# A change to a kernel

A Trainium2 kernel in raw Bass. Each change is traced through the code before it is run; then its result is given, and at the end why.

## The inputs

From the reference program:

~~~python
D_MODEL = 1024
BATCH = 1
SEQ = 256
DEPTH = 2
N_META = 16
N_A_LAYERS = DEPTH // 2
N_B_LAYERS = DEPTH - N_A_LAYERS
N_HEADS = 8
HEAD_DIM = D_MODEL // N_HEADS
N_KV_HEADS = 2
GROUP = N_HEADS // N_KV_HEADS
ROPE_THETA = 500000.0
IDX_HEADS = 4
IDX_DIM = 64
INDEX_TOPK = 256
Q_BLOCK = 128
PEER_HEADS = 8
PEER_QUERY_DIM = 256
PEER_HALF = PEER_QUERY_DIM // 2
N_KEYS = 128
N_EXPERTS = N_KEYS * N_KEYS
PEER_TOPK = 16
PEER_CHUNK = 128
RMS_EPS = 1e-6
A_Q = N_HEADS * HEAD_DIM
A_K = N_KV_HEADS * HEAD_DIM
A_V = N_KV_HEADS * HEAD_DIM
A_QI = IDX_HEADS * IDX_DIM
A_KI = IDX_DIM
A_WI = IDX_HEADS
A_COLS = A_Q + A_K + A_V + A_QI + A_KI + A_WI
A_SPLITS = [A_Q, A_Q + A_K, A_Q + A_K + A_V, A_Q + A_K + A_V + A_QI, A_Q + A_K + A_V + A_QI + A_KI]
kernel_name = "yoco_dsa_stickbreak_peer_meta"
_drawn_inputs = setup_inputs
def setup_inputs(seed: int = 0) -> dict:
    key = jax.random.key(seed)
    ks = jax.random.split(key, 20)
    f32 = jnp.float32
    hd = N_HEADS * HEAD_DIM
    def nrm(k, shape, scale):
        return jax.random.normal(k, shape, f32) * scale
    def gain(k, shape):
        return 1.0 + 0.02 * jax.random.normal(k, shape, f32)
    return {
        "x": nrm(ks[0], (BATCH, SEQ, D_MODEL), 1.0),
        "meta_tokens": nrm(ks[1], (N_META, D_MODEL), 1.0),
        "a_norm": gain(ks[2], (N_A_LAYERS, D_MODEL)),
        "a_w_in": nrm(ks[3], (N_A_LAYERS, D_MODEL, A_COLS), D_MODEL ** -0.5),
        "a_q_norm": gain(ks[4], (N_A_LAYERS, HEAD_DIM)),
        "a_k_norm": gain(ks[5], (N_A_LAYERS, HEAD_DIM)),
        "a_w_o": nrm(ks[6], (N_A_LAYERS, hd, D_MODEL), hd ** -0.5),
        "kv_norm": gain(ks[7], (D_MODEL,)),
        "kv_w": nrm(ks[8], (D_MODEL, 2 * N_KV_HEADS * HEAD_DIM), D_MODEL ** -0.5),
        "b_norm": gain(ks[9], (N_B_LAYERS, D_MODEL)),
        "b_w_q": nrm(ks[10], (N_B_LAYERS, D_MODEL, hd), D_MODEL ** -0.5),
        "b_w_o": nrm(ks[11], (N_B_LAYERS, hd, D_MODEL), hd ** -0.5),
        "ffn_norm": gain(ks[12], (DEPTH, D_MODEL)),
        "peer_w_q": nrm(ks[13], (DEPTH, D_MODEL, PEER_HEADS * PEER_QUERY_DIM), D_MODEL ** -0.5),
        "peer_subkeys": nrm(ks[14], (DEPTH, 2, N_KEYS, PEER_HALF), PEER_HALF ** -0.5),
        "peer_u": nrm(ks[15], (DEPTH, N_EXPERTS, D_MODEL), D_MODEL ** -0.5),
        "peer_v": nrm(ks[16], (DEPTH, N_EXPERTS, D_MODEL), 0.1),
    }
def setup_inputs(seed=0):
    import zlib
    import numpy as np
    out = dict(_drawn_inputs(seed))
    spreads = {}
    factors = {'a_q_norm': 8.0, 'a_k_norm': 8.0, 'kv_norm': 4.544, 'b_norm': 8.0, 'ffn_norm': 5.525}
    for name, (base, spread) in spreads.items():
        noise = np.random.default_rng([zlib.crc32(name.encode()), seed]).standard_normal(out[name].shape)
        drawn = base * np.exp(spread * noise) if base else spread * noise
        out[name] = __import__('jax').numpy.asarray(drawn.astype(out[name].dtype))
    for name, factor in factors.items():
        out[name] = (out[name] * factor).astype(out[name].dtype)
    return out
~~~

## The kernel

This version passes the check below. Parts that the changes do not touch are left out, as marked.

~~~python
from contextlib import ExitStack
import concourse.bass as bass
from concourse import mybir
F32 = mybir.dt.float32
U32 = mybir.dt.uint32
ALU = mybir.AluOpType
ACT = mybir.ActivationFunctionType
AX = mybir.AxisListType
P = 128
D = 1024
KC = D // P
META = 16
TILES = 3
NT = [META, P, P]
OFF = [0, META, META + P]
T = META + 2 * P
KEYS = [META, META + P, T]
HEADS = 8
KV = 2
GROUP = HEADS // KV
IDX_HEADS = 4
TOPK = 64
Q_COLS = HEADS * 128
# ... lines 24 to 26 left out
SEL = 16
# ... lines 28 to 30 left out
EPS = 1e-6
NEG = -1.0e30
MASKED = -3.0e38
TAKEN = -3.4e38
TAKEN_BELOW = -3.2e38
WB = 6
RING = 8
LAG = 13
TAIL = (9, 11, 13, 15)
XC = META + P
class Chain:
    def __init__(self, eng, sem):
        self.eng, self.sem, self.n = eng, sem, 0
# ... lines 44 to 48 left out
    def do(self, ins):
        self.mark(ins)
        self.need()
def build(nc, x, meta, a_norm, a_w_in, a_q_norm, a_k_norm, a_w_o, kv_norm, kv_w, b_norm, b_w_q, b_w_o,
# ... lines 53 to 55 left out
    with ExitStack() as ctx:
        def sb(name, cols, dt=F32, rows=P):
            return ctx.enter_context(nc.sbuf_tensor(name, [rows, cols], dt))
        def sem(name):
            return ctx.enter_context(nc.semaphore(name))
        bank = ctx.enter_context(nc.psum_tensor("banks", [P, 8, 512], F32))
        arena = sb("arena", 16 * D)
        ring = arena[:, :].rearrange("p (k d) -> p k d", d=D)
        w_r = arena[:, 0:KC * (A_COLS - Q_COLS)].rearrange("p (c n) -> p c n", n=A_COLS - Q_COLS)
# ... lines 65 to 70 stand in the diff
        xT = x1_t[:, :].rearrange("p (c n) -> p c n", n=XC)
# ... lines 72 to 74 left out
        QT = qt_t[:, :].rearrange("p (s m n) -> p s m n", s=2, n=XC)
        qm_t = sb("meta_queries_T", 2 * P)
        QM = qm_t[:, :].rearrange("p (c m) -> p c m", c=2)
        s_t = sb("scores", 9 * 2 * P)
        S0 = s_t[:, :].rearrange("p (h k) -> p h k", k=2 * P)
        xr_t = sb("x_rows", TILES * D)
        XR = xr_t[:, :].rearrange("p (i d) -> p i d", d=D)
        dg_t = sb("diagonals", 16 * P)
        DG = dg_t[:, :].rearrange("p (k m) -> p k m", m=P)
# ... lines 84 to 88 left out
        SC, WK = e_t[:, 0:T], e_t[:, T:2 * T]
        R4 = r_t.rearrange("p (h k) -> p h k", k=T)
# ... lines 91 to 97 left out
        oT = [a[:, :].rearrange("p (h n) -> p h n", h=HEADS) for a in o_t]
# ... lines 99 to 107 stand in the diff
        V = V_t[:, :].rearrange("p (i d) -> p i d", d=256)
# ... lines 109 to 114 left out
        WI = WI_t[:, :].rearrange("p (i h) -> p i h", i=TILES)
        BIAS = sb("bias", T)
        BIAS0 = sb("bias_T0", META)
        LATER = sb("later", T + 1)
# ... lines 119 to 126 left out
        skT = skT_t[:, :].rearrange("p (m k) -> p m k", k=P)
        ident = sb("ident", P)
        ones = sb("ones", 1)
        iota16 = sb("iota16", SEL)
        XS = sb("select_tokens", P)
        XSEL = sb("tokens_of_rows", META)
# ... lines 133 to 139 left out
        pick = sb("pick", SEL, U32)
# ... lines 141 to 146 left out
        GE = sb("gate_exp", SEL)
        GS = sb("gate_sum", 2)
        GA = [sb(f"gates{p}", SEL) for p in range(4)]
        DOT = [sb(f"dots{p}", SEL) for p in range(2)]
# ... lines 151 to 154 left out
        RT = sb("roots", 11)
# ... lines 156 to 161 stand in the diff
        s_small = sem("s_small")
        s_rope = sem("s_rope")
# ... lines 164 to 169 stand in the diff
        s_constp = sem("s_constp")
# ... lines 171 to 175 left out
        s_rstd = sem("s_rstd")
        s_xh = sem("s_xh")
        s_xhT = sem("s_xhT")
        s_xT = sem("s_xT")
        s_proj = sem("s_proj")
        s_pj = sem("s_pj")
        s_pjd = sem("s_pjd")
        s_hms = sem("s_hms")
        s_hroot = sem("s_hroot")
        s_roped = sem("s_roped")
        s_qkT = sem("s_qkT")
        s_qk = sem("s_qk")
        s_ix = sem("s_ix")
        s_qkd = sem("s_qkd")
        s_idx = sem("s_idx")
        s_relu = sem("s_relu")
# ... lines 192 to 200 left out
        s_PTd = sem("s_PTd")
        s_pv = sem("s_pv")
        s_oT = sem("s_oT")
        s_wo = sem("s_wo")
        s_res = sem("s_res")
# ... lines 206 to 209 left out
        s_S = sem("s_S")
# ... lines 211 to 222 left out
        NORM = {("a", 1): 0, ("a", 0): 1, ("a", 2): 2, ("f0", 1): 3, ("f0", 0): 4, ("f0", 2): 5,
                ("b", 0): 6, ("b", 1): 7, ("f1", 1): 8, ("b", 2): 9, ("f1", 2): 10}
        XTC = [2, 4, 6, 8, 10, 12, 14, 18, 20, 24, 26]
        GAIN = {"a": 0, "kv": 1, "b": 2, "f0": 3, "f1": 4}
        PARTS = {p: n + 1 for n, p in enumerate(((1, "x"), (0, "x"), (0, "k"), (1, "k"), (1, "qa"), (1, "qb"),
                                                 (2, "x"), (2, "k"), (2, "q"), (0, "q")))}
        EVICTED = {p: n + 1 for n, p in enumerate(((1, "x"), (0, "x"), (1, "qa"), (1, "qb"), (2, "x"), (2, "q"), (0, "q")))}
# ... lines 230 to 233 left out
        WITH_Q = {(1, "qa"): 1, (1, "qb"): 2, (2, "q"): 3, (0, "q"): 4}
        KEPT = {"x": 1, "k": 2, (2, "x"): 3, (2, "k"): 4}
        ATT = {(0, 1): 0, (0, 0): 1, (0, 2): 2, (1, 1): 3, (1, 2): 4}
        STEPS = {(0, 1): 0, (0, 2): 24, (1, 1): 48, (1, 2): 84}
# ... lines 238 to 242 left out
        EVENTS = {}
# ... lines 244 to 247 left out
        SCORES = {}
        for _l, _i, _n in ((0, 1, 4), (0, 2, 4), (0, 0, 1), (1, 1, 4), (1, 2, 4)):
# ... lines 250 to 256 stand in the diff
            return 2 - 2 * g + j if (l, i) == (0, 1) else (0, 4, 5)[j]
# ... lines 258 to 264 left out
        def weights_at(l, i, g):
            return XH[:, :].rearrange("p (j m) -> p j m", m=512) if (l, i, g) == (0, 1, 1) else PT
# ... lines 267 to 271 left out
        def first_block(l, i, kind):
            at = {"wo": 0, "pq": 8} if l == 0 else {"kv": 0, "bq": 4, "wo": 12, "pq": 20}
            return STEPS[l, i] + at[kind]
        GROUPS = ([(0, 1, j) for j in range(8)] + [(0, 0, 0)] + [(0, 2, j) for j in range(8)] +
                  [(1, 1, j) for j in range(8)] + [(1, 2, j) for j in range(8)])
        NG = len(GROUPS)
        ROUTE_STEPS = 9
# ... lines 279 to 285 stand in the diff
            return [(k, name, l, i, g) for k, name in zip(slots, ("logits", "soft_a", "soft_b", "turn", "turned", "pv"))] + \
                ([(slots[2] + 1, "soft_c", l, i, g), (slots[2] + 2, "soft_d", l, i, g)] if l else [])
        def norm_work(k, kind, i):
            return [(k, "norm", kind, i), (k + 1, "xhT", kind, i), (k + 2, "xT", kind, i)]
        def blocks_work(name, what, blocks, slots):
# ... lines 291 to 301 stand in the diff
                    norm_work(70, "f0", 0) + [(71, "xrow0"), (72, "xrow", 0, 0)] +
                    norm_work(72, "f0", 2) + [(74, "xrow", 0, 2)] +
                    blocks_work(*pq, range(16), (75, 77, 79, 81, 83, 84, 86, 88, 90, 92, 94, 96, 98, 100, 102, 104)) +
                    [(84, "scores", 0, 2, 0), (91, "scores", 0, 2, 1), (98, "scores", 0, 2, 2), (106, "scores", 0, 2, 3),
                     (106, "scores", 0, 0, 0)])
        def attention_b(i):
            wo, pq = ("wo", (1, i)), ("pq", (1, i))
            return ((norm_work(18, "b", 0) if i == 1 else []) + norm_work(20 if i == 1 else 19, "b", i) +
                    blocks_work("kv", (i,), range(0, 4), (24, 26, 28, 30)) +
# ... lines 311 to 327 left out
        def _(sp):
# ... lines 329 to 351 left out
            for b, (kind, m) in enumerate(STREAM):
                if b >= WB:
                    sp.wait_ge(s_wbu, b - WB + 1)
                if b == STEPS[1, 1]:
# ... lines 356 to 362 stand in the diff
            sp.wait_ge(s_out, 32)
        @block.gpsimd
        def _(pool):
# ... lines 366 to 390 left out
            def u_rows_of(n, k):
                if k == 0:
                    pool.wait_ge(s_ids, n + 1)
                    if n == 0:
                        pool.wait_ge(s_proj, PARTS[2, "k"])
                if 16 * n + k >= RING:
# ... lines 397 to 404 stand in the diff
            for s in range(16 * NG + LAG):
# ... lines 406 to 410 left out
        def _(act):
            c = Chain(act, s_actc)
            A = act.activation
            def norm(kind, i):
# ... lines 415 to 428 left out
                act.wait_ge(s_rstd, k + 1)
                A(XH[:n, :], hx[:n, i, :], ACT.Copy, scale=RS[:n, k:k + 1]).then_inc(s_xh, 1)
            def project(i, part):
# ... lines 432 to 438 stand in the diff
                    for h in range(4):
# ... lines 440 to 445 left out
                ins.then_inc(s_pj, 1)
# ... lines 447 to 453 stand in the diff
                if part in ("qa", "qb"):
                    src = bank[:, 4 if part == "qa" else 5, :].rearrange("p (h n) -> p h n", n=n)
# ... lines 456 to 459 left out
            def select(i):
                n, keys = NT[i], KEYS[i]
                act.wait_ge(s_idx, i)
                if i == 1:
                    src = bank[:n, 0:2, :].rearrange("p b (t k) -> p t b k", k=256)[:, :, :, :keys]
                    A(R4[:n, :, :keys].rearrange("p (t b) k -> p t b k", b=2), src, ACT.Relu, scale=IDX_SCALE).then_inc(s_relu, 1)
                else:
                    A(R4[:n, 0:3, :keys], bank[:n, 0:3, :keys], ACT.Relu, scale=IDX_SCALE)
                    A(R4[:n, 3, :keys], bank[:n, 6, :keys], ACT.Relu, scale=IDX_SCALE).then_inc(s_relu, 1)
            def soft(l, i, g):
                n, keys, t = NT[i], KEYS[i], ATT[l, i]
                u = 2 * t + g
                act.wait_ge(s_e1, u + 1)
                if l == 0:
                    z = logits_at(l, i, g)[:n, :, :keys]
                    A(z, z, ACT.Exp).then_inc(s_e2, 1)
                else:
                    c.do(A(E4[:n, :, :keys], E4[:n, :, :keys], ACT.Exp, scale=-1.0))
                    A(E4[:n, :, :keys], E4[:n, :, :keys], ACT.Ln, bias=1.0).then_inc(s_e2, 1)
            def soft_d(l, i, g):
                n, keys, u = NT[i], KEYS[i], 2 * ATT[l, i] + g
                act.wait_ge(s_e3, u - 6 + 1)
                A(L[:n, :, :keys], L[:n, :, :keys], ACT.Exp).then_inc(s_probb, 1)
            def turned(l, i, g):
# ... lines 484 to 489 stand in the diff
                A(oT[i][:, GROUP * g:GROUP * (g + 1), :],
                  bank[:, pv_bank(l, i, g), :GROUP * n].rearrange("p (h n) -> p h n", n=n), ACT.Copy).then_inc(s_oT, 1)
            def pq(l, i, m):
                if m % 4 < 3:
                    return
                q, e, se = m // 4, EVENTS[l, i, "pq", m // 4], SCORES[l, i, m // 4]
                w = XC if (l, i) == (0, 2) else P
                b = 2 + 2 * (e % 2)
# ... lines 498 to 503 stand in the diff
                A(QT[:, q % 2, :, 0:w].rearrange("p (b m) n -> p b m n", b=2), src, ACT.Copy).then_inc(s_ev, 1)
            def scores(l, i, q):
                se = SCORES[l, i, q]
                act.wait_ge(s_s, se + 1)
                if i == 0:
                    A(S0[:, 8, :], bank[:, 0, 0:2 * P], ACT.Copy).then_inc(s_S, 1)
                    return
# ... lines 511 to 517 stand in the diff
                e = EVENTS[1, i, "kv", 0]
                act.wait_ge(s_wbu, first_block(1, i, "kv") + 4)
# ... lines 520 to 524 left out
            def bq(i, m):
                if m % 4 < 3:
                    return
                e = EVENTS[1, i, "bq", m // 4]
# ... lines 529 to 535 stand in the diff
            project(1, "x")
# ... lines 537 to 542 left out
            qk(1, "qa")
# ... lines 544 to 559 stand in the diff
            def gelu(n, half):
                a = slice(8 * half, 8 * half + 8)
                act.wait_ge(s_dots, 16 * n + 8 * half + 8)
# ... lines 563 to 565 left out
            def diagonals(n, half):
                act.wait_ge(s_act, 2 * n + half + 1)
                w, own = (P, ident) if GROUPS[n][1] else (META, XSEL)
                for k in range(8 * half, 8 * half + 8):
# ... lines 570 to 582 stand in the diff
# ... lines 583 to 597 left out
        def _(dve):
# ... lines 599 to 654 left out
            def project(i):
                n, b = NT[i], PBANK[i, "k"]
                dve.wait_ge(s_proj, PARTS[i, "k"])
                dve.tensor_copy(PJ[i, "k"][:n, 8:10, :], bank[:n, b, 0:256].rearrange("p (b d) -> p b d", d=P))
                dve.tensor_copy(V[:n, i, :], bank[:n, b, 256:512]).then_inc(s_pjd, 1)
            def index(i):
                n, pj, a = NT[i], PJ[i, "x"], 0 if i else 4
                dve.wait_ge(s_pj, EVICTED[i, "x"])
# ... lines 663 to 669 stand in the diff
                if part == "k":
                    dve.wait_ge(s_pjd, COPIED[i])
# ... lines 672 to 693 stand in the diff
                dve.tensor_copy(qiT[i][:, :, :], bank[:, b, 0:256].rearrange("p (h n) -> p h n", n=P))
                if i == 1:
                    dve.tensor_copy(kiT[:, 0:META], bank[:, b, 384:400])
# ... lines 697 to 722 stand in the diff
                    dve.wait_ge(s_PTp, u + 1)
                    for j in range(i):
                        kn = NT[j]
                        ins = dve.tensor_copy(weights_at(l, i, g)[:kn, j, :GROUP * n], bank[:kn, turn_bank(l, i, g, j), :GROUP * n])
                    ins.then_inc(s_PTd, 1)
# ... lines 728 to 771 left out
            def res(l, i, m):
# ... lines 773 to 775 left out
# ... lines 776 to 782 stand in the diff
                norm("a", i)
# ... lines 784 to 796 left out
            k_out(1)
# ... lines 798 to 825 stand in the diff
                elif p == 1:
# ... lines 827 to 879 left out
            def fin(n):
                l, i = ENDS[n]
                dve.wait_ge(s_vused, 16 * n + 16 - (len(TAIL) if n == NG - 1 else 0))
# ... lines 883 to 888 stand in the diff
                    slot = k % RING
                    dve.wait_ge(s_ld[slot], 16 * (2 * n + k // RING + 1))
# ... lines 891 to 911 left out
        def _(pe):
            mm = pe.matmul
            def put(dst, src):
                return pe.transpose(dst, src, ident[:src.shape[0], :src.shape[0]])
# ... lines 916 to 918 left out
            for m in range(4):
                ins = put(bank[:, 1, P * m:P * m + P], sk_rows[:, m, :])
# ... lines 921 to 933 stand in the diff
                src, o = (xT, META) if i == 1 else (xT2, META if i else 0)
                if chunks[0] == 0:
# ... lines 936 to 938 left out
                    elif part in ("qa", "qb"):
                        pe.wait_ge(s_relu, 1)
# ... lines 941 to 950 stand in the diff
                    if cc % 4 == 0 and (i, part) in ((1, "x"), (0, "k"), (1, "qa"), (1, "qb")):
                        pe.wait_ge(s_win[2 * ("x", "k", "qa", "qb").index(part) + cc // 4], 16)
                    cols = [(0, 512), (512, 1024)] if part == "q" else [(1792, 1856)] if (i, part) == (0, "x") else [PCOLS[part]]
# ... lines 954 to 959 stand in the diff
                pe.wait_ge(s_ix, INDEXED[0 if i == 1 else 2])
                b = 2 if i == 1 else 6
                if i == 2:
                    pe.wait_ge(s_pjd, COPIED[0])
                for m in range(3):
                    ins = put(bank[:, b, P * m:P * m + P], PJ[i, "x"][:, 12 + m, :])
                if i == 1:
                    ins = put(bank[:, b, 384:400], PJ[0, "x"][:META, 14, :])
# ... lines 968 to 975 stand in the diff
                        a = 256 + META * m
                        ins = put(bank[:, b, a:a + META], PJ[0, "k"][:META, 8 + m, :])
                ins.then_inc(s_qkT, 1)
# ... lines 979 to 986 stand in the diff
                for h in range(h0, h1):
# ... lines 988 to 995 stand in the diff
                for h in range(IDX_HEADS):
                    r = slice(64 * (h % 2), 64 * (h % 2) + 64)
                    dst = bank[:n, h % 2, 256 * (h // 2):256 * (h // 2) + keys] if i == 1 else bank[:n, (0, 1, 2, 6)[h], :keys]
                    ins = mm(dst, qiT[i][r, h // 2, :], kiT[r, :keys], start=True, stop=True)
                ins.then_inc(s_idx, 1)
            def logits(l, i, g):
                n, keys = NT[i], KEYS[i]
                if (l, i) == (0, 1):
                    pe.wait_ge(s_qk, WITH_Q[1, "qb" if g else "qa"])
                    if g == 0:
                        pe.wait_ge(s_pjd, COPIED[1])
# ... lines 1007 to 1012 stand in the diff
                for h in range(GROUP):
                    ins = mm(logit_banks(l, i, g)[:, h, :], qT[i][:, GROUP * g + h, :], kT[:, g, :keys], start=True, stop=True)
                ins.then_inc(s_logit, 1)
            def turn(l, i, g):
                n, u = NT[i], 2 * ATT[l, i] + g
                if l == 0:
                    pe.wait_ge(s_prob, u + 1)
                else:
                    pe.wait_ge(s_probb, u - 6 + 1)
                for j in range(i + 1):
                    for h in range(GROUP):
                        ins = put(bank[:, turn_bank(l, i, g, j), h * n:h * n + n],
                                  logits_at(l, i, g)[:n, h, OFF[j]:OFF[j] + P])
                ins.then_inc(s_PTp, 1)
            def pv(l, i, g):
                n, u = NT[i], 2 * ATT[l, i] + g
                pe.wait_ge(s_PT, u + 1)
                if i:
                    pe.wait_ge(s_PTd, PTD[l, i] + g + 1)
                for j in range(i + 1):
                    kn = NT[j]
# ... lines 1034 to 1040 stand in the diff
            def two_banks(e):
                if e >= 2:
                    pe.wait_ge(s_ev, e - 1)
                return 2 + 2 * (e % 2)
# ... lines 1045 to 1050 stand in the diff
                    pe.wait_ge(s_res, WO_CHUNK[l, i] + 1)
# ... lines 1052 to 1061 left out
            def pq(l, i, m):
                o, w = (0, META + P) if (l, i) == (0, 2) else (META, P)
# ... lines 1064 to 1071 stand in the diff
                        a = w * (q % 2)
                        ins = mm(bank[:, to + q // 2, a:a + w], ws[:, k, P * q:P * q + P], xT[:, cc, o:o + w],
                                 start=cc == 0 and q % 2 == 0, stop=cc == KC - 1, skip_group_check=True)
                ins.then_inc(s_wbu, 1)
            def scores(l, i, q):
# ... lines 1077 to 1087 stand in the diff
                    ins = mm(bank[:, m, :], XS[:META, :], XH[:META, 512 * m:512 * m + 512], start=True, stop=True)
                ins.then_inc(s_xr0, 1)
            def kv(i, m):
# ... lines 1091 to 1132 left out
            project(1, "qb", range(4, 8))
# ... lines 1134 to 1164 stand in the diff
                w, slot = (P if i else META), RING + k % RING
# ... lines 1166 to 1188 left out
    cols = []
# ... lines 1190 to 1193 left out
    return np.ascontiguousarray(np.concatenate(cols, axis=1).astype(np.float32))
# ... lines 1195 to 1209 left out
~~~

## The check

Each version is built for the chip and then run in the instruction-level simulator with its race detector on. The run must end, and the outputs must be finite and agree with the reference within bounds. A version can fail by a data race, a semaphore race, a deadlock, NaN or inf, wrong values, a read of memory that it has not written, or a refusal by the build. The simulator fills memory that was never written with NaN and refuses most reads of bytes that still belong to an earlier tile. The race detector takes semaphore waits and drains, with what follows from them, as order. Queue order serves between TensorE's matmuls and transposes, except in the row-tile case below; on another engine it does not order a compute instruction's write after an earlier compute instruction's read, whatever the distance. It also counts as data races, when nothing orders them, two engines on one PSUM bank and 32-partition quadrant, reads included; two matmuls from different row tiles of one tiling mode into one bank and quadrant; and two Pool instructions in which different Q7 cores both read or both write the same 16 partitions, the cores being counted from each operand's start partition. A wait on an engine's compute instruction covers its earlier compute instructions. Most reads of SBUF or PSUM bytes last written under another tensor's name are refused, padding included.

## Change 1, to the kernel above

~~~diff
--- before.py
+++ after.py
@@ -65,6 +65,7 @@
         w_q = arena[:, 8 * D:8 * D + KC * Q_COLS].rearrange("p (c n) -> p c n", n=Q_COLS)
         wb_t = sb("weight_blocks", WB * D)
         wb = wb_t[:, :].rearrange("p (s c n) -> p s c n", s=WB, n=512)
+        wb1 = wb_t[:, :].rearrange("p (s c n) -> p s c n", s=WB, n=256)
         hx_t = sb("residual", TILES * D)
         hx = hx_t[:, :].rearrange("p (i d) -> p i d", d=D)
         x1_t = sb("x_norm_T", KC * XC)
@@ -99,9 +100,9 @@
         oT = [oT[0], oT[1], oT[1]]
         PJ = {1: s_t[:, 0:1920], 0: xr_t[:, 0:1920], 2: re_t[:, 256:2176]}
         PJ = {(i, part): a for i, a in PJ.items() for part in ("x", "k", "qa", "qb")}
-        PJ[0, "q"], PJ[2, "q"] = xr_t[:, 0:Q_COLS], xr_t[:, 2 * D:2 * D + Q_COLS]
+        PJ[0, "q"], PJ[2, "q"], PJ[2, "k"] = xr_t[:, 0:Q_COLS], xr_t[:, 2 * D:2 * D + Q_COLS], s_t[:, D:D + 1280]
         PJ = {k: a.rearrange("p (b d) -> p b d", d=P) for k, a in PJ.items()}
-        JUNK, TMPX = DG[:, 0:8, :], dg_t[:, D:D + 160]
+        JUNK, JUNKQ, TMPX = DG[:, 0:8, :], DG[:, 8:16, :], dg_t[:, D:D + 160]
         XH = sb("x_norm", D)
         grow = sb("ffn_gain_row", D)
         V_t = sb("values", TILES * 256)
@@ -156,6 +157,7 @@
         RS = sb("rstd", 11)
         nt_ = sb("newton", 1)
         hs = sb("head_sums", 40)
+        hs0 = sb("head_sums0", 40)
         red = sb("reductions", 24)
         m8 = sb("max8", 8)
         s_x = [sem(f"s_x{i}") for i in range(TILES)]
@@ -164,6 +166,10 @@
         s_win = [sem(f"s_win{c}") for c in range(8)]
         s_wb = [sem(f"s_wb{k}") for k in range(WB)]
         s_wbu = sem("s_wbu")
+        s_wqu = sem("s_wqu")
+        s_h0 = sem("s_h0")
+        s_h0s = sem("s_h0s")
+        s_h0S = sem("s_h0S")
         s_ev = sem("s_ev")
         s_grow = sem("s_grow")
         s_const = sem("s_const")
@@ -250,7 +256,7 @@
             for _q in range(_n):
                 SCORES[_l, _i, _q] = len(SCORES)
         WO_CHUNK = {(0, 1): 0, (0, 2): 2, (1, 1): 4, (1, 2): 6}
-        PBANK = {(1, "x"): 3, (0, "x"): 7, (0, "k"): 6, (1, "k"): 2, (1, "qa"): 0, (1, "qb"): 1, (2, "x"): 7, (2, "k"): 6,
+        PBANK = {(1, "x"): 3, (0, "x"): 7, (0, "k"): 6, (1, "k"): 2, (1, "qa"): 0, (1, "qb"): 1, (2, "x"): 7, (2, "k"): 7,
                  (2, "q"): 6, (0, "q"): 6}
         PCOLS = {"x": (1536, A_COLS), "k": (1024, 1536), "qa": (0, 512), "qb": (512, 1024)}
         def turn_bank(l, i, g, j):
@@ -279,7 +285,7 @@
         ROUTE_AT = {}
         for _m in range(1, NG):
             for _p in range(ROUTE_STEPS):
-                _at = max(16 * (_m - 1) - 3, 0) + _p
+                _at = (15 if _m == 2 else max(16 * (_m - 1) - 3, 0)) + _p
                 ROUTE_AT.setdefault(divmod(_at, 16), []).append((_m, _p))
         ENDS = {7: (0, 1), 8: (0, 0), 16: (0, 2), 24: (1, 1), 32: (1, 2)}
         def half_work(l, i, g, slots):
@@ -291,11 +297,14 @@
             return [(k, name, *what, m) for m, k in zip(blocks, slots, strict=True)]
         def attention_a():
             wo, pq = ("wo", (0, 2)), ("pq", (0, 2))
-            return (blocks_work("pq", (0, 1), range(8, 16), (9, 10, 11, 12, 13, 14, 15, 16)) +
-                    [(12, "scores", 0, 1, 2), (16, "scores", 0, 1, 3)] +
-                    [(17, "qk", 2, "q"), (18, "qkT", 2, "q"), (19, "qk_out", 2, "q"),
-                     (20, "qk", 0, "q"), (21, "qkT", 0, "q"), (22, "qk_out", 0, "q")] +
+            return ([(2, "pj", 2, "q"), (9, "pj", 0, "q")] +
+                    [(k, "pick", 2, range(r, r + 1)) for k, r in zip((9, 10, 11, 12), range(4, 8))] +
+                    blocks_work("pq", (0, 1), range(4, 8), (10, 11, 12, 13)) + [(14, "scores", 0, 1, 1)] +
+                    [(15, "qk_a", 2, "q"), (15, "qk", 2, "q"), (17, "qk_b", 2, "q"), (18, "qkT", 2, "q"), (18, "qk_out", 2, "q"),
+                     (17, "qk_a", 0, "q"), (17, "qk", 0, "q"), (19, "qk_b", 0, "q"), (20, "qkT", 0, "q"), (20, "qk_out", 0, "q")] +
+                    blocks_work("pq", (0, 1), range(8, 12), (15, 17, 19, 21)) + [(23, "scores", 0, 1, 2)] +
                     half_work(0, 0, 0, (24, 24, 24, 25, 25, 26)) + half_work(0, 0, 1, (27, 27, 27, 28, 28, 29)) +
+                    blocks_work("pq", (0, 1), range(12, 16), (24, 26, 28, 29)) + [(30, "scores", 0, 1, 3)] +
                     half_work(0, 2, 0, (31, 31, 33, 35, 37, 38)) + half_work(0, 2, 1, (40, 40, 42, 44, 46, 47)) +
                     blocks_work(*wo, range(0, 4), (48, 51, 53, 56)) + [(58, "res", 0, 2, 0)] +
                     blocks_work(*wo, range(4, 8), (59, 61, 64, 67)) + [(69, "res", 0, 2, 1)] +
@@ -356,7 +365,11 @@
                     sp.wait_ge(s_xr, 3)
                     sp.dma_start(grow[:, :], ffn_norm[1:2].broadcast_to([P, D])).then_inc(s_grow, 16)
                 at, cols = 2 * (m % 4), 512 * (m // 4)
-                sp.dma_start(wb[:, b % WB, :, :], rows[kind][:, at:at + 2, cols:cols + 512]).then_inc(s_wb[b % WB], 16)
+                if STEPS[0, 1] + 8 <= b < STEPS[0, 1] + 12:
+                    at, cols = 4 * (m % 2), 256 * (m // 2)
+                    sp.dma_start(wb1[:, b % WB, :, :], rows[kind][:, at:at + 4, cols:cols + 256]).then_inc(s_wb[b % WB], 16)
+                else:
+                    sp.dma_start(wb[:, b % WB, :, :], rows[kind][:, at:at + 2, cols:cols + 512]).then_inc(s_wb[b % WB], 16)
             for i in (1, 2):
                 sp.wait_ge(s_fin, FIN[1, i])
                 sp.dma_start(out[0, (i - 1) * P:i * P, :], hx[:, i, :]).then_inc(s_out, 16)
@@ -397,8 +410,11 @@
                     pool.wait_ge(s_dots, 16 * n + k + 1 - RING)
                 gather(u_rows, IDS[n % 4], k, k % RING)
             def v_rows_of(n, k):
-                if n == 0 and k == 0:
-                    pool.wait_ge(s_proj, PARTS[0, "q"])
+                if n == 0 and k < RING:
+                    if k < RING - 1:
+                        pool.wait_ge(s_wqu, k + 1)
+                    else:
+                        pool.wait_ge(s_proj, PARTS[0, "q"])
                 if 16 * n + k >= RING:
                     pool.wait_ge(s_vused, 16 * n + k + 1 - RING)
                 gather(v_rows, IDS[n % 4], k, RING + k % RING)
@@ -432,7 +448,14 @@
                 n, b, pj = NT[i], PBANK[i, part], PJ[i, part]
                 act.wait_ge(s_proj, PARTS[i, part])
                 if part == "q":
-                    ins = A(pj[:n, 0:8, :], bank[:n, b:b + 2, :].rearrange("p b (h d) -> p (b h) d", d=P), ACT.Copy)
+                    src, own = bank[:n, b:b + 2, :].rearrange("p b (h d) -> p (b h) d", d=P), hs if i else hs0
+                    A(pj[:n, 0:8, :], src, ACT.Copy)
+                    for h in range(8):
+                        ins = A(JUNKQ[:n, h, :], src[:, h, :], ACT.Square, accum_out=own[:n, h:h + 1])
+                elif part == "k":
+                    A(pj[:n, 8:10, :], bank[:n, b, 0:256].rearrange("p (h d) -> p h d", d=P), ACT.Copy)
+                    A(V[:n, i, :], bank[:n, b, 256:512], ACT.Copy).then_inc(s_pjd, 1)
+                    return
                 elif part != "x":
                     h0 = HEAD_RANGE[part][0]
                     A(pj[:n, h0:h0 + 4, :], bank[:n, b, :].rearrange("p (h d) -> p h d", d=P), ACT.Copy)
@@ -447,7 +470,8 @@
             def qk(i, part):
                 n, h0, h1 = NT[i], *HEAD_RANGE[part]
                 act.wait_ge(s_hms, NORMED[i, part])
-                A(hs[:n, 20 + h0:20 + h1], hs[:n, h0:h1], ACT.Sqrt).then_inc(s_hroot, 1)
+                own = hs0 if (i, part) == (0, "q") else hs
+                A(own[:n, 20 + h0:20 + h1], own[:n, h0:h1], ACT.Sqrt).then_inc(s_hroot, 1)
             def qk_out(i, part):
                 n, (h0, h1) = NT[i], HEAD_RANGE[part]
                 act.wait_ge(s_qkT, TURNED[i, part])
@@ -484,6 +508,8 @@
                 n, u = NT[i], 2 * ATT[l, i] + g
                 act.wait_ge(s_PTp, u + 1)
                 A(weights_at(l, i, g)[:n, i, :GROUP * n], bank[:n, turn_bank(l, i, g, i), :GROUP * n], ACT.Copy).then_inc(s_PT, 1)
+                if (l, i, g) == (0, 1, 0):
+                    A(weights_at(l, i, g)[:META, 0, :GROUP * n], bank[:META, turn_bank(l, i, g, 0), :GROUP * n], ACT.Copy).then_inc(s_PTd, 1)
             def pv(l, i, g):
                 n, u = NT[i], 2 * ATT[l, i] + g
                 act.wait_ge(s_pv, u + 1)
@@ -498,6 +524,9 @@
                 act.wait_ge(s_wbu, first_block(l, i, "pq") + m + 1)
                 if se:
                     act.wait_ge(s_s, se - 1)
+                if (l, i, q) == (0, 1, 0):
+                    A(QT[:, 0, 2:4, 0:P], bank[:, b + 1, 0:2 * P].rearrange("p (m n) -> p m n", n=P), ACT.Copy).then_inc(s_ev, 1)
+                    return
                 src = bank[:, b:b + 2, 0:2 * w].rearrange("p b (m n) -> p b m n", n=w)
                 if w == XC:
                     A(QM[:, :, :].rearrange("p c (h t) -> p h c t", t=META)[:, 2 * q:2 * q + 2], src[:, :, :, 0:META], ACT.Copy)
@@ -511,7 +540,19 @@
                 if (l, i) != (0, 1):
                     prev = {(0, 2): 0, (1, 1): 9, (1, 2): 17}[l, i]
                     act.wait_ge(s_ids, prev + 2 * q + 2)
+                if (l, i) == (0, 1):
+                    act.wait_ge(s_rstd, NORM["f0", 1] + 1)
+                    h, root = 1 if q == 0 else 0, RS[:, NORM["f0", 1]:NORM["f0", 1] + 1]
+                    A(S0[:, 2 * q + h:2 * q + 2, :], bank[:, q % 2, 2 * P * h:].rearrange("p (h k) -> p h k", k=2 * P), ACT.Copy,
+                      scale=root).then_inc(s_S, 1)
+                    return
                 A(S0[:, 2 * q:2 * q + 2, :], bank[:, q % 2, :].rearrange("p (h k) -> p h k", h=2), ACT.Copy).then_inc(s_S, 1)
+            def first_head():
+                act.wait_ge(s_wbu, first_block(0, 1, "pq") + 2)
+                A(QT[:, 0, 0:2, 0:P], bank[:, 2, 0:2 * P].rearrange("p (m n) -> p m n", n=P), ACT.Copy).then_inc(s_h0, 1)
+                act.wait_ge(s_h0s, 1)
+                act.wait_ge(s_rstd, NORM["f0", 1] + 1)
+                A(S0[:, 0, :], bank[:, 1, 0:2 * P], ACT.Copy, scale=RS[:, NORM["f0", 1]:NORM["f0", 1] + 1]).then_inc(s_h0S, 1)
             def kv(i, m):
                 if m < 3:
                     return
@@ -529,7 +570,7 @@
                 act.wait_ge(s_wbu, first_block(1, i, "bq") + m + 1)
                 A(qT[i][:, m - 3:m + 1, :], bank[:, 2 + 2 * (e % 2), :].rearrange("p (h n) -> p h n", n=P), ACT.Copy).then_inc(s_ev, 1)
             gap = {"norm": norm, "qk": qk, "qk_out": qk_out, "soft_a": soft, "soft_d": soft_d, "turned": turned,
-                   "pv": pv, "pq": pq, "scores": scores, "kv": kv, "bq": bq}
+                   "pv": pv, "pq": pq, "scores": scores, "kv": kv, "bq": bq, "pj": project}
             act.wait_ge(s_const, 2)
             norm("a", 1)
             norm("a", 0)
@@ -544,16 +585,17 @@
             project(1, "qb")
             qk_out(1, "qa")
             qk(1, "qb")
+            A(GE[:, 0:1], ones[:, 0:1], ACT.Exp)
+            project(2, "x")
             qk_out(1, "qb")
-            for g in range(2):
-                soft(0, 1, g)
-            project(2, "x")
-            for g in range(2):
-                turned(0, 1, g)
-                pv(0, 1, g)
+            soft(0, 1, 0)
+            turned(0, 1, 0)
+            soft(0, 1, 1)
+            pv(0, 1, 0)
+            turned(0, 1, 1)
+            pv(0, 1, 1)
             select(2)
             norm("f0", 1)
-            qk(2, "k")
             def gate_exp(m):
                 act.wait_ge(s_best, m + 1)
                 A(GE[:, :], best[:, :], ACT.Exp, bias=nb0[:, :], accum_out=GS[:, 0:1]).then_inc(s_gexp, 1)
@@ -570,13 +612,12 @@
                     if n and k % 4 == 0:
                         act.wait_ge(s_vused, 16 * (n - 1) + k + 4)
                     A(DG[:, k, :w], own[:, :], ACT.Copy, scale=AV[n % 2][:, k:k + 1]).then_inc(s_DG, 1)
-            for q in range(2):
-                pq(0, 1, 4 * q + 3)
-                scores(0, 1, q)
-                if q == 0:
-                    gate_exp(0)
-            project(2, "q")
-            project(0, "q")
+            first_head()
+            pq(0, 1, 3)
+            project(2, "k")
+            scores(0, 1, 0)
+            gate_exp(0)
+            qk(2, "k")
             for n in range(NG + 1):
                 if n:
                     gelu(n - 1, 1)
@@ -663,7 +704,7 @@
                 heads = pj[:n, 12:15, :].rearrange("p b (t d) -> p (b t) d", d=64)
                 c.do(rotate(heads[:, a:5, :], i, 8, 32, 5 - a, TMPX))
                 dve.tensor_copy(pj[:n, 14, 64:128], pj[:n, 14, 0:64]).then_inc(s_ix, 1)
-            def qk(i, part):
+            def qk(i, part, half=0):
                 n, p, pj = NT[i], NORMED[i, part], PJ[i, part]
                 h0, h1 = HEAD_RANGE[part]
                 heads = h1 - h0
@@ -672,22 +713,31 @@
                 else:
                     dve.wait_ge(s_pj, EVICTED[i, part])
                 qk = pj[:n, h0:h1, :]
-                ms, rs, rt, tmp = (hs[:n, 10 * m + h0:10 * m + h1] for m in range(4))
+                own = hs0 if (i, part) == (0, "q") else hs
+                ms, rs, rt, tmp = (own[:n, 10 * m + h0:10 * m + h1] for m in range(4))
+                if half == 1:
+                    ts(ms, ms, 1.0 / P, EPS, ALU.mult, ALU.add).then_inc(s_hms, 1)
+                    return
                 if p > 1:
                     dve.wait_ge(s_roped, p - 1)
                 if (i, part) == (2, "k"):
                     dve.wait_ge(s_pv, 2)
-                if part in ("q", "k"):
+                if part == "k":
                     sq = TMP[:n, :heads * P].rearrange("p (h d) -> p h d", d=P)
                     c.do(tt(sq, qk, qk, ALU.mult))
                     c.do(dve.reduce_sum(ms, sq, AX.X))
-                ts(ms, ms, 1.0 / P, EPS, ALU.mult, ALU.add).then_inc(s_hms, 1)
+                if half == 0:
+                    ts(ms, ms, 1.0 / P, EPS, ALU.mult, ALU.add).then_inc(s_hms, 1)
                 dve.wait_ge(s_hroot, p)
                 c.do(inverse_root(rs, ms, rt, tmp))
                 c.do(tt(qk, qk, rs.unsqueeze(2).broadcast_to([n, heads, P]), ALU.mult))
                 gain = kg if part == "k" else qg
                 c.do(tt(qk, qk, gain[:n, :].unsqueeze(1).broadcast_to([n, heads, P]), ALU.mult))
                 rotate(qk, i, 16, 0, heads).then_inc(s_roped, 1)
+            def qk_a(i, part):
+                qk(i, part, 1)
+            def qk_b(i, part):
+                qk(i, part, 2)
             def index_out(i):
                 dve.wait_ge(s_qkT, TURNED["x" if i == 1 else (2, "x")])
                 b = 2 if i == 1 else 6
@@ -697,26 +747,28 @@
                 dve.tensor_copy(kiT[:, OFF[i]:OFF[i] + P], bank[:, b, 256:384]).then_inc(s_qkd, 1)
             def k_out(i):
                 dve.wait_ge(s_qkT, TURNED["k" if i == 1 else (2, "k")])
-                b = 3 if i == 1 else 7
+                b = 3 if i == 1 else 0
                 if i == 1:
                     dve.tensor_copy(kT[:, :, 0:META], bank[:, b, 256:288].rearrange("p (h n) -> p h n", n=META))
                 dve.tensor_copy(kT[:, :, OFF[i]:OFF[i] + P], bank[:, b, 0:256].rearrange("p (h n) -> p h n", n=P)).then_inc(s_qkd, 1)
             def later(i, strict):
                 a = P + META - OFF[i] + strict
                 return LATER[:NT[i], a:a + KEYS[i]]
-            def select(i):
+            def select(i, rounds=range(TOPK // 8)):
                 n, keys = NT[i], KEYS[i]
-                dve.wait_ge(s_relu, i)
-                c.do(ts(SC[:n, :keys], R4[:n, 0, :keys], WI[:n, i, 0:1], None, ALU.mult))
-                for h in range(1, IDX_HEADS):
-                    c.do(stt(SC[:n, :keys], R4[:n, h, :keys], WI[:n, i, h:h + 1], SC[:n, :keys], ALU.mult, ALU.add))
-                c.do(tt(SC[:n, :keys], SC[:n, :keys], later(i, 0), ALU.min))
-                for r in range(TOPK // 8):
+                if rounds[0] == 0:
+                    dve.wait_ge(s_relu, i)
+                    c.do(ts(SC[:n, :keys], R4[:n, 0, :keys], WI[:n, i, 0:1], None, ALU.mult))
+                    for h in range(1, IDX_HEADS):
+                        c.do(stt(SC[:n, :keys], R4[:n, h, :keys], WI[:n, i, h:h + 1], SC[:n, :keys], ALU.mult, ALU.add))
+                    c.do(tt(SC[:n, :keys], SC[:n, :keys], later(i, 0), ALU.min))
+                for r in rounds:
                     src, dst = (SC, WK) if r % 2 == 0 else (WK, SC)
                     c.do(dve.max(m8[:n, :], src[:n, :keys]))
                     c.do(dve.match_replace(dst[:n, :keys], m8[:n, :], src[:n, :keys], TAKEN))
-                c.do(ts(BIAS[:n, :keys], dst[:n, :keys], TAKEN_BELOW, NEG, ALU.is_gt, ALU.mult))
-                c.do(tt(BIAS[:n, :keys], BIAS[:n, :keys], later(i, 0), ALU.min))
+                if rounds[-1] == TOPK // 8 - 1:
+                    c.do(ts(BIAS[:n, :keys], SC[:n, :keys], TAKEN_BELOW, NEG, ALU.is_gt, ALU.mult))
+                    c.do(tt(BIAS[:n, :keys], BIAS[:n, :keys], later(i, 0), ALU.min))
             def turned(l, i, g):
                 n, u = NT[i], 2 * ATT[l, i] + g
                 if i:
@@ -776,7 +828,7 @@
                 if (l, i) == (0, 2):
                     tt(hx[:META, 0, d], hx[:META, 0, d], bank[:META, 4, :], ALU.add)
                 tt(hx[:, i, d], hx[:, i, d], bank[:, 3 + 2 * m, :], ALU.add).then_inc(s_res, 1)
-            gap = {"norm": norm, "xT": xt, "qk": qk, "soft_a": soft_a, "soft_b": soft_b, "soft_c": soft_c, "soft_d": soft_d,
+            gap = {"norm": norm, "xT": xt, "qk_a": qk_a, "qk_b": qk_b, "pick": select, "soft_a": soft_a, "soft_b": soft_b, "soft_c": soft_c, "soft_d": soft_d,
                    "turned": turned, "res": res,
                    "xrow": xrow}
             for i in (1, 0):
@@ -798,28 +850,26 @@
             qk(1, "qb")
             for g in range(2):
                 soft_a(0, 1, g)
-            for g in range(2):
                 soft_b(0, 1, g)
-            turned(0, 1, 0)
             index(2)
             turned(0, 1, 1)
             index_out(2)
-            select(2)
+            select(2, range(0, 4))
             res(0, 1, 0)
             res(0, 1, 1)
+            xt("f0", 1)
             norm("f0", 1)
-            xt("f0", 1)
-            project(2)
-            qk(2, "k")
             xrow(0, 1)
-            k_out(2)
             def route(m, p):
                 l, i, j = GROUPS[m]
                 s0 = S0[:, j if i else 8, :]
                 if p:
                     c.need()
                 if p == 0:
-                    dve.wait_ge(s_S, SCORES[l, i, j // 2] + 1)
+                    if m:
+                        dve.wait_ge(s_S, SCORES[l, i, j // 2] + 1)
+                    else:
+                        dve.wait_ge(s_h0S, 1)
                     for h in range(2):
                         ins = dve.max(top[:, 16 * h:16 * h + 8], s0[:, P * h:P * h + P])
                     c.mark(ins)
@@ -883,6 +933,8 @@
                 tt(hx[:NT[i], i, :], hx[:NT[i], i, :], bank[:NT[i], 6:8, :].rearrange("p b n -> p (b n)"), ALU.add).then_inc(s_fin, 1)
             for p in range(ROUTE_STEPS):
                 route(0, p)
+            qk(2, "k")
+            k_out(2)
             for n in range(NG):
                 x_row = XR[:, GROUPS[n][1], :]
                 for k in range(16):
@@ -921,13 +973,19 @@
             ins.then_inc(s_tr, 1)
             def xht(kind, i):
                 k, n = NORM[kind, i], NT[i]
-                pe.wait_ge(s_xh, k + 1)
+                src = XH[:n, :]
+                if (kind, i) == ("f0", 1):
+                    src = hx[:n, i, :]
+                else:
+                    pe.wait_ge(s_xh, k + 1)
                 for hf in range(2):
+                    if (kind, i) == ("f0", 1):
+                        pe.wait_ge(s_res, hf + 1)
                     if k:
                         pe.wait_ge(s_xT, XTC[k - 1])
                     for m in range(4):
                         cc = 4 * hf + m
-                        ins = put(bank[:, 4 + hf, m * n:m * n + n], XH[:n, P * cc:P * cc + P])
+                        ins = put(bank[:, 4 + hf, m * n:m * n + n], src[:, P * cc:P * cc + P])
                     ins.then_inc(s_xhT, 1)
             def project(i, part, chunks=range(KC)):
                 n, b = NT[i], PBANK[i, part]
@@ -941,10 +999,10 @@
                     elif (i, part) == (2, "x"):
                         pe.wait_ge(s_pj, EVICTED[0, "x"])
                     elif (i, part) == (2, "k"):
+                        pe.wait_ge(s_pj, EVICTED[2, "x"])
+                    elif (i, part) == (2, "q"):
                         pe.wait_ge(s_relu, 2)
-                    elif (i, part) == (2, "q"):
                         pe.wait_ge(s_pjd, COPIED[2])
-                        pe.wait_ge(s_qkd, KEPT[2, "k"])
                     elif (i, part) == (0, "q"):
                         pe.wait_ge(s_pj, EVICTED[2, "q"])
                 for cc in chunks:
@@ -954,6 +1012,8 @@
                     for m, (a, z) in enumerate(cols):
                         w = w_q[:, cc, a:z] if a < Q_COLS else w_r[:, cc, a - Q_COLS:z - Q_COLS]
                         ins = mm(bank[:n, b + m, :z - a], src[:, cc, o:o + n], w, start=cc == 0, stop=cc == KC - 1)
+                    if (i, part) == (0, "q") and cc < KC - 1:
+                        ins.then_inc(s_wqu, 1)
                 if chunks[-1] == KC - 1:
                     ins.then_inc(s_proj, 1)
             def index_t(i):
@@ -968,8 +1028,10 @@
                 ins.then_inc(s_qkT, 1)
             def k_t(i):
                 pe.wait_ge(s_roped, NORMED[i, "k"])
-                b = 3 if i == 1 else 7
+                b = 3 if i == 1 else 0
                 pe.wait_ge(s_pj, EVICTED[i, "x"])
+                if i == 2:
+                    pe.wait_ge(s_S, 1)
                 for m in range(2):
                     ins = put(bank[:, b, P * m:P * m + P], PJ[i, "k"][:, 8 + m, :])
                     if i == 1:
@@ -979,8 +1041,11 @@
             def qk_t(i, part):
                 n, pj, (h0, h1) = NT[i], PJ[i, part], HEAD_RANGE[part]
                 pe.wait_ge(s_roped, NORMED[i, part])
-                if part == "q":
-                    pe.wait_ge(s_S, 4)
+                if (i, part) == (2, "q"):
+                    pe.wait_ge(s_S, 2)
+                    pe.wait_ge(s_qkd, KEPT[2, "k"])
+                elif part == "q":
+                    pe.wait_ge(s_qk, WITH_Q[2, "q"])
                 else:
                     pe.wait_ge(s_xT, XTC[NORM["a", 2]])
                 b = {"q": 0, "qa": 4, "qb": 5}[part]
@@ -988,8 +1053,6 @@
                     a = (h - h0) * n
                     ins = put(bank[:, b + a // 512, a % 512:a % 512 + n], pj[:n, h, :])
                 ins.then_inc(s_qkT, 1)
-                if part == "q":
-                    pe.wait_ge(s_qk, WITH_Q[i, part])
             def select(i):
                 n, keys = NT[i], KEYS[i]
                 pe.wait_ge(s_qkd, KEPT["x" if i == 1 else (2, "x")])
@@ -1007,6 +1070,8 @@
                         pe.wait_ge(s_qkd, KEPT["k"])
                     else:
                         pe.wait_ge(s_pj, EVICTED[1, "qb"])
+                elif l == 0 and g == 0:
+                    pe.wait_ge(s_S, 4 if i else 3)
                 if l == 1 and g == 0:
                     pe.wait_ge(s_ev, EVENTS[1, i, "bq", 1] + 1)
                     pe.wait_ge(s_S, SCORES[(0, 0, 0) if i == 1 else (1, 1, 3)] + 1)
@@ -1034,7 +1099,8 @@
                     ins = mm(bank[:, pv_bank(l, i, g), :GROUP * n], V[:kn, j, P * g:P * g + P], weights_at(l, i, g)[:kn, j, :GROUP * n],
                              start=j == 0, stop=j == i)
                 ins.then_inc(s_pv, 1)
-                pe.wait_ge(s_oT, u + 1)
+                if (l, i) != (0, 1):
+                    pe.wait_ge(s_oT, u + 1)
             def weights(b):
                 pe.wait_ge(s_wb[b % WB], 16 * (b // WB + 1))
                 return wb[:, b % WB, :, :]
@@ -1045,6 +1111,8 @@
             def wo(l, i, m):
                 b = first_block(l, i, "wo") + m
                 if (l, i) == (0, 1):
+                    if m % 4 == 0:
+                        pe.wait_ge(s_oT, m // 4 + 1)
                     m = WO_FIRST[m]
                 hf = m // 4
                 if (l, i) == (0, 2) and m == 4:
@@ -1064,8 +1132,17 @@
                 b, e = first_block(l, i, "pq") + m, EVENTS[l, i, "pq", m // 4]
                 if m == 0:
                     pe.wait_ge(s_xT, XTC[NORM[("f0", "f1")[l], i]])
+                    pe.wait_ge(s_relu, 2)
                 to = two_banks(e) if m % 4 == 0 else 2 + 2 * (e % 2)
                 ws = weights(b)
+                if (l, i) == (0, 1) and m < 4:
+                    for k in range(4):
+                        cc = 4 * (m % 2) + k
+                        for q in range(2):
+                            ins = mm(bank[:, to + m // 2, P * q:P * q + P], wb1[:, b % WB, k, P * q:P * q + P], xT[:, cc, o:o + w],
+                                     start=cc == 0 and q == 0, stop=cc == KC - 1, skip_group_check=True)
+                    ins.then_inc(s_wbu, 1)
+                    return
                 for k in range(2):
                     cc = 2 * (m % 4) + k
                     for q in range(4):
@@ -1077,11 +1154,18 @@
                 se = SCORES[l, i, q]
                 if se:
                     pe.wait_ge(s_S, se)
+                if se == 2:
+                    pe.wait_ge(s_qk, WITH_Q[0, "q"])
                 pe.wait_ge(s_ev, EVENTS[l, i or 2, "pq", q if i else 3] + 1)
-                for k in range(4 if i else 2):
+                for k in range(2 if se == 0 else 0, 4 if i else 2):
                     qs = QM[:, k, :] if i == 0 else QT[:, q % 2, k, :][:, META:XC] if (l, i) == (0, 2) else QT[:, q % 2, k, 0:P]
                     ins = mm(bank[:, q % 2, P * k:P * k + P], qs, skT[:, 2 * l + k % 2, :], start=True, stop=True)
                 ins.then_inc(s_s, 1)
+            def first_scores():
+                pe.wait_ge(s_h0, 1)
+                for k in range(2):
+                    ins = mm(bank[:, 1, P * k:P * k + P], QT[:, 0, k, 0:P], skT[:, k, :], start=True, stop=True)
+                ins.then_inc(s_h0s, 1)
             def xrow0():
                 pe.wait_ge(s_xh, NORM["f0", 0] + 1)
                 for m in range(2):
@@ -1134,31 +1218,34 @@
             qk_t(1, "qa")
             project(2, "x", range(0, 3))
             logits(0, 1, 0)
-            project(2, "x", range(3, 6))
+            project(2, "x", range(3, 8))
             qk_t(1, "qb")
             logits(0, 1, 1)
-            project(2, "x", range(6, 8))
+            project(2, "k", range(0, 2))
             turn(0, 1, 0)
+            project(2, "k", range(2, 4))
             pv(0, 1, 0)
-            for m in range(2):
+            project(2, "k", range(4, 5))
+            wo(0, 1, 0)
+            turn(0, 1, 1)
+            wo(0, 1, 1)
+            pv(0, 1, 1)
+            index_t(2)
+            wo(0, 1, 2)
+            wo(0, 1, 3)
+            select(2)
+            for m in range(4, 8):
                 wo(0, 1, m)
-            index_t(2)
-            turn(0, 1, 1)
-            pv(0, 1, 1)
-            wo(0, 1, 2)
-            select(2)
-            for m in range(3, 8):
-                wo(0, 1, m)
-            project(2, "k")
             xht("f0", 1)
-            for m in range(4):
+            project(2, "k", range(5, 6))
+            for m in range(3):
                 pq(0, 1, m)
+            first_scores()
+            pq(0, 1, 3)
+            project(2, "k", range(6, 8))
+            scores(0, 1, 0)
+            project(2, "q")
             k_t(2)
-            scores(0, 1, 0)
-            for m in range(4, 8):
-                pq(0, 1, m)
-            scores(0, 1, 1)
-            project(2, "q")
             project(0, "q")
             def v_sum(n, k):
                 l, i, j = GROUPS[n]
~~~

### Trace

1. Hunks in order.
- Views and tensors: `wb1`, a 256-column view of `wb_t`; `PJ[2,"k"]` moves to `s_t`; `JUNKQ` is `DG[:, 8:16]`; `hs0`; semaphores `s_wqu`, `s_h0`, `s_h0s`, `s_h0S`.
- `PBANK[2,"k"]` goes 6 to 7. Route 2 starts at step 15. `attention_a` gets new slots.
- SP: four pq blocks are loaded in the `wb1` shape. Pool: the first v rows wait on `s_wqu`.
- ACT: `project` evicts q with squares, and (2,"k"); `turned(0,1,0)` copies the META block; the first head is split off; scores are scaled by `RS`; an Exp goes into `GE`.
- DVE: `qk` in halves, `select` in round ranges, `xt` before `norm`, `qk(2,"k")` after route 0.
- PE: `xht("f0",1)` reads `hx`; waits are moved; the prologue is reordered.

2. Do the `wb1` blocks agree on both sides? SP, m=0: `at, cols` = 0,0; m=1: 4,0; m=2: 0,256; m=3: 4,256. PE uses `cc = 4 * (m % 2) + k`, bank `to + m // 2`, columns `P*q` for q in 0..1. For m=2, cc=0..3 meet columns 256..511, going to bank 3. Both views hold 1024 columns per slot. `start=cc == 0 and q == 0` clears the bank's bits once; q=1 at cc=0 finds them clear and overwrites, as the Trainium skill's PSUM page states for two groups in one bank. The sum is sound.

3. First head. `first_head` waits for `s_wbu` at `first_block + 2`, so bank 2 is whole; PE goes on in bank 3, a different bank. `first_scores` writes bank 1, columns 0..255, after `s_h0`. `scores(0,1,0)` does k=2,3 into bank 0, columns 256..511; ACT reads `2*P*h` with h=1 into `S0[:,1]`. `scores(0,1,1)` reuses bank 1 after `s_S` 1, an ACT instruction later than the bank 1 read. Select(2) had banks 0, 1, 2 and 6; `pe.wait_ge(s_relu, 2)` in `pq` at m=0 closes that. QT[0] is rewritten for q=2 after `s_s` 1, which covers `first_scores`.

4. Is dropping the normalization before `xT` a value fault? `src = hx[...]` is transposed without the root; the projection and subkey product are linear per token, and the score rows are tokens, so `scale=root` per partition restores it. All four q of (0,1) and head 0 take the scale after `s_rstd`. `xht` waits `s_res` 1 and then 2 before each half. `XH` is still normalized by ACT for `xrow(0,1)`. The values agree.

5. `s_PTd` now has two incrementers. ACT makes count 1; DVE makes count 2 in `turned(0,1,1)` after `s_PTp` 2. PE issues turn 1 after pv 0, which waited `s_PTd` 1. The increments are ordered. `s_pjd`: DVE makes the earlier two; PE waits `COPIED[1]` in logits before `project(2,"k")`, and ACT's increment follows that matmul's `s_proj`. No mix.

6. `PJ[2,"k"]`: heads 8..9 lie at `s_t` columns 1024+1024..2303, which is S0[8]. S0[0..7] does not touch it, and `scores(0,0,0)` writes S0[8] only at step 106. ACT writes both heads before `qk(2,"k")` reads them behind `s_pjd`.

7. Bank 7 for (2,"k"): PE starts after `EVICTED[2,"x"]`, so the old contents are out. ACT's `project(2,"x")` now precedes `qk_out(1,"qb")`; PE finishes (2,"x") before `qk_t(1,"qb")`, so no cycle forms. `project(2,"q")` on banks 6 and 7 waits `s_relu` 2 and `COPIED[2]`. `k_t(2)` in bank 0 waits `s_S` 1; `qk_t(2,"q")` on banks 0 and 1 waits `s_S` 2 and `KEPT[2,"k"]`; (0,"q") waits the copy of (2,"q"); score 2 in bank 0 waits `WITH_Q[0,"q"]`.

8. V rows over `w_q`. Slot 8+k begins at column 8D + kD, the start of w_q chunk k, with equal 1024 columns. `s_wqu` k+1 follows chunk k's second matmul of the last user, `project(0,"q")`; k=7 waits `s_proj`. Ordered, chunk by chunk.

9. Split `select(2)`. Round 3 writes SC, round 4 reads SC, round 7 writes SC; BIAS comes from SC after round 7 at step 12. Does anything use `e_t` meanwhile? `qk(2,"k")` uses TMP, whose definition is left out; its `dve.wait_ge(s_pv, 2)` points to storage that pv reads, not SC. BIAS is next needed at step 31.

10. Square scratch. `JUNKQ` covers `TMPX`; index(2) ended before `s_ix`, which PE awaited ahead of the q projection. Between (2,"q") and (0,"q") PE waits `EVICTED[2,"q"]`, so the second squares follow the first. `hs0` keeps the second tile's sums apart from `hs`; `accum_out` fills columns 0..7 before they are read, and `qk_a` waits `s_pj`.

11. Gap order. DVE: `qk_a(2)` 15, `qk_b(2)` 17, then `qk_a(0)` 17, `qk_b(0)` 19. ACT roots at 15 and 17. PE transposes at 18 and 20; scores 2 at 23. Route 2 at 15 needs `s_S` 2, given by ACT at 14; it ends at 23, before Pool reaches its rows at s=32. Route 3 starts at 29. No cycle is seen.

12. Removed `s_oT` wait after pv of (0,1). `wo` waits `s_oT` 1 at m=0 and 2 at m=4. Between, PE runs `index_t(2)` in bank 6, `wo` 2 and 3, and `select(2)` in banks 0, 1, 2 and 6, without `s_oT` 2. Would one of these hit the bank of pv(0,1,1) still being read? `pv_bank` is left out, so printed lines show no conflict. `xht` in banks 4 and 5 comes after `s_oT` 2.

13. pq blocks 12..15 now run at 24..29 in banks 4 and 5 (e=3), beside (0,0) halves whose turn is in bank 0. `logit_banks` is left out; the new `s_S` 3 for i=0 and 4 for i=2 fit banks shared with scores. ACT `pj(0,"q")` at step 9 must precede v sums in bank 6; the placing of `diagonals(0,0)` is left out as well.

14. The added Exp writes `GE[:,0:1]`, rewritten by `gate_exp(0)` behind `s_best`, which depends on the later `s_h0S`. Its source `ones` is a constant whose writer is in left-out lines.

15. Weighing. No printed line shows a fault. The riskiest new access is PE writing after pv(0,1,1) without `s_oT` 2, closed for `xht` by `pe.wait_ge(s_oT, m // 4 + 1)` and otherwise resting on the unseen bank choice. Next is the pq accumulation in banks 4 and 5 beside the (0,0) logits. If one of them breaks, a bank race would be met first. The forecast is a pass.

Verdict before the run: it passes the check (chance of passing: 66 in 100).

### Result

The version passed the check. It also gave the right result on a Trainium2 chip.

## Why change 1 passed

A near version deadlocked:

~~~text
DeadlockException: Deadlock detected!
simulate(): machine quiescent with 7 timeline(s) still parked — deadlock:
  Core 0: ACT waits for DVE, DVE waits for ACT.
  Core 0: ACT is stuck at I-5019 (EventSemaphore, just before kernel.py:607): s_dots (Sem186) is 110 and must be >= 112. DVE I-7248 (TensorScalarPtr, kernel.py:945) would add 1, but comes 3 instructions after I-7244, where DVE is stuck; 417 more instructions would add to it.
  Core 0: DVE is stuck at I-7244 (Max, kernel.py:874): s_S (Sem182) is 7 and must be >= 9. ACT I-5023 (Activation, kernel.py:549) would add 1, but comes 3 instructions after I-5019, where ACT is stuck; 9 more instructions would add to it.
[cut]
~~~

From that version to this one (the hunks that bear on the fault; one other is left out):

~~~diff
--- before.py
+++ after.py
@@ -305,13 +305,13 @@
                     blocks_work("pq", (0, 1), range(8, 12), (15, 17, 19, 21)) + [(23, "scores", 0, 1, 2)] +
                     half_work(0, 0, 0, (24, 24, 24, 25, 25, 26)) + half_work(0, 0, 1, (27, 27, 27, 28, 28, 29)) +
+                    blocks_work("pq", (0, 1), range(12, 16), (24, 26, 28, 29)) + [(30, "scores", 0, 1, 3)] +
                     half_work(0, 2, 0, (31, 31, 33, 35, 37, 38)) + half_work(0, 2, 1, (40, 40, 42, 44, 46, 47)) +
-                    blocks_work("pq", (0, 1), range(12, 16), (48, 49, 50, 51)) + [(53, "scores", 0, 1, 3)] +
-                    blocks_work(*wo, range(0, 4), (54, 57, 59, 62)) + [(64, "res", 0, 2, 0)] +
-                    blocks_work(*wo, range(4, 8), (65, 67, 70, 73)) + [(75, "res", 0, 2, 1)] +
-                    norm_work(76, "f0", 0) + [(77, "xrow0"), (78, "xrow", 0, 0)] +
-                    norm_work(78, "f0", 2) + [(80, "xrow", 0, 2)] +
-                    blocks_work(*pq, range(16), (81, 83, 85, 87, 89, 90, 92, 94, 96, 98, 100, 102, 104, 106, 108, 110)) +
-                    [(90, "scores", 0, 2, 0), (97, "scores", 0, 2, 1), (104, "scores", 0, 2, 2), (112, "scores", 0, 2, 3),
-                     (112, "scores", 0, 0, 0)])
+                    blocks_work(*wo, range(0, 4), (48, 51, 53, 56)) + [(58, "res", 0, 2, 0)] +
+                    blocks_work(*wo, range(4, 8), (59, 61, 64, 67)) + [(69, "res", 0, 2, 1)] +
+                    norm_work(70, "f0", 0) + [(71, "xrow0"), (72, "xrow", 0, 0)] +
+                    norm_work(72, "f0", 2) + [(74, "xrow", 0, 2)] +
+                    blocks_work(*pq, range(16), (75, 77, 79, 81, 83, 84, 86, 88, 90, 92, 94, 96, 98, 100, 102, 104)) +
+                    [(84, "scores", 0, 2, 0), (91, "scores", 0, 2, 1), (98, "scores", 0, 2, 2), (106, "scores", 0, 2, 3),
+                     (106, "scores", 0, 0, 0)])
         def attention_b(i):
             wo, pq = ("wo", (1, i)), ("pq", (1, i))
~~~

The most fragile place is the step order shared by DVE's routes and ACT's score copies. `_at = (15 if _m == 2 else max(16 * (_m - 1) - 3, 0)) + _p` puts route 8, group (0, 0, 0), at step 109. `dve.wait_ge(s_S, SCORES[l, i, j // 2] + 1)` then asks for 9, since `SCORES[0, 0, 0]` is 8. `(106, "scores", 0, 2, 3)` and `(106, "scores", 0, 0, 0)` supply copies 8 and 9 three steps earlier.

The near version placed blocks 12 to 15 at 48 to 51 and pushed what followed six steps later, so both copies stood at 112, three steps after route 8. Its message fits: `s_S` is 7 and must be 9, and `s_dots` is 110, the dots of steps 0 to 109. ACT waits for 112, which is `16 * n + 8 * half + 8` for n = 6, half = 1; its missing copies come behind that wait, and DVE's missing dots behind the route. Each engine runs its queue in order, so neither moves.

Placing blocks 12 to 15 at 24, 26, 28 and 29, with their scores at 30, leaves 106 unchanged. The deciding rule follows from the code: a score copy must stand in ACT's queue ahead of any wait for dots that DVE makes only after the route needing that copy; a copy at a step before the route's keeps to this.

The trace in hindsight. The forecast was right. Step 11 came nearest: it set the copy at 14 against route 2 at 15, but checked only routes 2 and 3 before "No cycle is seen"; route 8 at 109 against the copies at 106 was never tested. Step 6 named 106 only for a storage overlap. Steps 12 and 13 rested on the left-out `pv_bank` and `logit_banks`, step 13 also on the placing of `diagonals`, step 9 on TMP, step 14 on the writer of `ones`. The pass settles these doubts for the checker, and the correct chip result shows no harm in that run.

To carry over. When work is moved between step slots shared by several in-order engines, recompute for every route the step of its semaphore wait and the step of the copy that satisfies it, the last routes included, because shifting a whole tail can move a copy behind its route.
